# Sum of squares for the FFN norms and the second mixer norm as two fp32r matmuls over a high/low split, with ACT, DVE and PE handing the halves on

A Trainium2 kernel in raw Bass, reviewed for correctness before it was run.

## The reference

~~~python
import math
import jax, jax.numpy as jnp
from jax import lax
import numpy as np
D_MODEL = 1024
BATCH = 1
SEQ = 512
DEPTH = 2
N_MEM = 256
NORM_EPS = 1e-6
ROPE_THETA = 500000.0
HEAD_DIM = 64
ROT_DIM = HEAD_DIM // 4
BLOCK = 128
LRU_WIDTH = D_MODEL
LRU_HEADS = 4
LRU_HEAD_DIM = LRU_WIDTH // LRU_HEADS
CONV_WIDTH = 4
LRU_C = 8.0
B_HEADS = 8
B_WIDTH = B_HEADS * HEAD_DIM
DILATED_PATTERN = ((128, 1), (512, 4), (2048, 16))
C_HEADS = 16
C_KV_HEADS = 2
C_WINDOW = 128
C_Q_WIDTH = C_HEADS * HEAD_DIM
C_KV_WIDTH = C_KV_HEADS * HEAD_DIM
C_QKV = C_Q_WIDTH + 2 * C_KV_WIDTH
XA_HEADS = 4
XA_HEAD_DIM = 128
XA_WIDTH = XA_HEADS * XA_HEAD_DIM
D_FF = -(-8 * D_MODEL // (3 * 256)) * 256
AB_IN = 2 * LRU_WIDTH + 3 * B_WIDTH
AB_SPLITS = (LRU_WIDTH, 2 * LRU_WIDTH, 2 * LRU_WIDTH + B_WIDTH, 2 * LRU_WIDTH + 2 * B_WIDTH)
AB_OUT = LRU_WIDTH + B_WIDTH
N_EVEN = (DEPTH + 1) // 2
N_ODD = DEPTH // 2
NEG = -1e30
kernel_name = "hybrid_rglru_dilated_swa_sink_block"
def rms_norm(x, g):
    xf = x.astype(jnp.float32)
    xf = xf * lax.rsqrt(jnp.mean(xf * xf, axis=-1, keepdims=True) + NORM_EPS)
    return (xf * g.astype(jnp.float32)).astype(x.dtype)
def rope_tables(L):
    inv = ROPE_THETA ** (-jnp.arange(0, ROT_DIM, 2, dtype=jnp.float32) / ROT_DIM)
    ang = jnp.arange(L, dtype=jnp.float32)[:, None] * inv[None, :]
    return jnp.cos(ang), jnp.sin(ang)
def partial_rope(x, cos, sin):
    half = ROT_DIM // 2
    cos = cos.astype(x.dtype)
    sin = sin.astype(x.dtype)
    x1 = x[..., :half]
    x2 = x[..., half:ROT_DIM]
    return jnp.concatenate([x1 * cos - x2 * sin, x2 * cos + x1 * sin, x[..., ROT_DIM:]], axis=-1)
def banded_attention(q, k, v, max_dist, sinks=None):
    Bsz, Hq, L, hd = q.shape
    Hkv = k.shape[1]
    G = Hq // Hkv
    nb = -(-L // BLOCK)
    Lp = nb * BLOCK
    pad = ((0, 0), (0, 0), (0, Lp - L), (0, 0))
    qb = jnp.pad(q, pad).reshape(Bsz, Hkv, G, nb, BLOCK, hd)
    kb = jnp.pad(k, pad).reshape(Bsz, Hkv, nb, BLOCK, hd)
    vb = jnp.pad(v, pad).reshape(Bsz, Hkv, nb, BLOCK, hd)
    def band(t):
        prev = jnp.pad(t, ((0, 0), (0, 0), (1, 0), (0, 0), (0, 0)))[:, :, :nb]
        return jnp.concatenate([prev, t], axis=3)
    kband, vband = band(kb), band(vb)
    s = jnp.einsum('bhgnqd,bhnkd->bhgnqk', qb, kband).astype(jnp.float32) * (hd ** -0.5)
    blk = jnp.arange(nb)[:, None, None]
    qpos = blk * BLOCK + jnp.arange(BLOCK)[None, :, None]
    kpos = (blk - 1) * BLOCK + jnp.arange(2 * BLOCK)[None, None, :]
    dist = qpos - kpos
    mask = (dist >= 0) & (dist <= max_dist) & (kpos >= 0)
    s = jnp.where(mask, s, NEG)
    m = jnp.max(s, axis=-1, keepdims=True)
    if sinks is not None:
        sk = sinks.astype(jnp.float32).reshape(1, Hkv, G, 1, 1, 1)
        m = jnp.maximum(m, sk)
        e = jnp.exp(s - m)
        den = jnp.sum(e, axis=-1, keepdims=True) + jnp.exp(sk - m)
    else:
        e = jnp.exp(s - m)
        den = jnp.sum(e, axis=-1, keepdims=True)
    p = e / den
    lse = (m + jnp.log(den))[..., 0]
    o = jnp.einsum('bhgnqk,bhnkd->bhgnqd', p.astype(v.dtype), vband)
    o = o.reshape(Bsz, Hq, Lp, hd)[:, :, :L]
    lse = lse.reshape(Bsz, Hq, Lp)[:, :, :L]
    return o, lse
def dilated_attention(q, k, v):
    Bsz, H, L, hd = q.shape
    outs, lses = [], []
    for window, d in DILATED_PATTERN:
        Ld = L // d
        def to_strided(t):
            return t.reshape(Bsz, H, Ld, d, hd).transpose(0, 1, 3, 2, 4).reshape(Bsz, H * d, Ld, hd)
        o, lse = banded_attention(to_strided(q), to_strided(k), to_strided(v), window // d)
        outs.append(o.reshape(Bsz, H, d, Ld, hd).transpose(0, 1, 3, 2, 4).reshape(Bsz, H, L, hd))
        lses.append(lse.reshape(Bsz, H, d, Ld).transpose(0, 1, 3, 2).reshape(Bsz, H, L))
    w = jax.nn.softmax(jnp.stack(lses, axis=0), axis=0)
    o = jnp.sum(w[..., None] * jnp.stack(outs, axis=0).astype(jnp.float32), axis=0)
    return o.astype(q.dtype)
def causal_depthwise_conv(x, w, b):
    L = x.shape[1]
    xp = jnp.pad(x, ((0, 0), (CONV_WIDTH - 1, 0), (0, 0)))
    y = b + xp[:, 0:L] * w[0]
    for tap in range(1, CONV_WIDTH):
        y = y + xp[:, tap:tap + L] * w[tap]
    return y
def block_diag_linear(x, w, b):
    Bsz, L, _ = x.shape
    xh = x.reshape(Bsz, L, LRU_HEADS, LRU_HEAD_DIM)
    y = jnp.einsum('blhi,hij->blhj', xh, w) + b
    return y.reshape(Bsz, L, LRU_WIDTH)
def rg_lru(x, wa, ba, wx, bx, lam):
    r = jax.nn.sigmoid(block_diag_linear(x, wa, ba).astype(jnp.float32))
    i = jax.nn.sigmoid(block_diag_linear(x, wx, bx).astype(jnp.float32))
    log_a = -LRU_C * r * jax.nn.softplus(-lam.astype(jnp.float32))
    a = jnp.exp(log_a)
    u = jnp.sqrt(-jnp.expm1(2.0 * log_a)) * (i * x.astype(jnp.float32))
    def combine(left, right):
        a1, b1 = left
        a2, b2 = right
        return a1 * a2, a2 * b1 + b2
    _, h = lax.associative_scan(combine, (a, u), axis=1)
    return h.astype(x.dtype)
def lru_dilated_mixer(h, cos, sin, w_in, conv_w, conv_b, wa, ba, wx, bx, lam, w_out):
    Bsz, L, _ = h.shape
    proj = h @ w_in
    x_br, y_br, q, k, v = jnp.split(proj, list(AB_SPLITS), axis=-1)
    rec = rg_lru(causal_depthwise_conv(x_br, conv_w, conv_b), wa, ba, wx, bx, lam) * jax.nn.gelu(y_br)
    def heads(t):
        return t.reshape(Bsz, L, B_HEADS, HEAD_DIM).transpose(0, 2, 1, 3)
    q = partial_rope(heads(q), cos, sin)
    k = partial_rope(heads(k), cos, sin)
    att = dilated_attention(q, k, heads(v)).transpose(0, 2, 1, 3).reshape(Bsz, L, B_WIDTH)
    return jnp.concatenate([rec, att], axis=-1) @ w_out
def swa_sink_mixer(h, cos, sin, w_qkv, b_qkv, sinks, w_out, b_out):
    Bsz, L, _ = h.shape
    proj = h @ w_qkv + b_qkv
    q, k, v = jnp.split(proj, [C_Q_WIDTH, C_Q_WIDTH + C_KV_WIDTH], axis=-1)
    q = partial_rope(q.reshape(Bsz, L, C_HEADS, HEAD_DIM).transpose(0, 2, 1, 3), cos, sin)
    k = partial_rope(k.reshape(Bsz, L, C_KV_HEADS, HEAD_DIM).transpose(0, 2, 1, 3), cos, sin)
    v = v.reshape(Bsz, L, C_KV_HEADS, HEAD_DIM).transpose(0, 2, 1, 3)
    o, _ = banded_attention(q, k, v, C_WINDOW - 1, sinks)
    return o.transpose(0, 2, 1, 3).reshape(Bsz, L, C_Q_WIDTH) @ w_out + b_out
def memory_cross_attention(h, mem_n, wq, wkv, wo):
    Bsz, L, _ = h.shape
    M = mem_n.shape[1]
    q = (h @ wq).reshape(Bsz, L, XA_HEADS, XA_HEAD_DIM)
    k, v = jnp.split(mem_n @ wkv, 2, axis=-1)
    k = k.reshape(Bsz, M, XA_HEADS, XA_HEAD_DIM)
    v = v.reshape(Bsz, M, XA_HEADS, XA_HEAD_DIM)
    s = jnp.einsum('blhd,bmhd->bhlm', q, k).astype(jnp.float32) * (XA_HEAD_DIM ** -0.5)
    p = jax.nn.softmax(s, axis=-1)
    o = jnp.einsum('bhlm,bmhd->blhd', p.astype(v.dtype), v).reshape(Bsz, L, XA_WIDTH)
    return o @ wo
def swiglu(h, w_gate_up, w_down):
    gate, up = jnp.split(h @ w_gate_up, 2, axis=-1)
    return (jax.nn.silu(gate) * up) @ w_down
def setup_inputs(seed: int = 0) -> dict:
    key = jax.random.key(seed)
    ks = jax.random.split(key, 32)
    f32 = jnp.float32
    def nrm(k, shape, fan_in):
        return jax.random.normal(k, shape, f32) * (fan_in ** -0.5)
    def gain(k, shape):
        return 1.0 + 0.02 * jax.random.normal(k, shape, f32)
    def small(k, shape):
        return 0.01 * jax.random.normal(k, shape, f32)
    a_c = jax.random.uniform(ks[8], (N_EVEN, LRU_WIDTH), f32, 0.9, 0.999)
    a0 = a_c ** (1.0 / LRU_C)
    lru_lambda = jnp.log(a0) - jnp.log1p(-a0)
    return {
        "x": jax.random.normal(ks[0], (BATCH, SEQ, D_MODEL), f32),
        "mem": jax.random.normal(ks[1], (BATCH, N_MEM, D_MODEL), f32),
        "mix_norm": gain(ks[2], (DEPTH, D_MODEL)),
        "ab_w_in": nrm(ks[3], (N_EVEN, D_MODEL, AB_IN), D_MODEL),
        "lru_conv_w": nrm(ks[4], (N_EVEN, CONV_WIDTH, LRU_WIDTH), CONV_WIDTH),
        "lru_conv_b": small(ks[5], (N_EVEN, LRU_WIDTH)),
        "lru_wa": nrm(ks[6], (N_EVEN, LRU_HEADS, LRU_HEAD_DIM, LRU_HEAD_DIM), LRU_HEAD_DIM),
        "lru_ba": small(ks[7], (N_EVEN, LRU_HEADS, LRU_HEAD_DIM)),
        "lru_wx": nrm(ks[9], (N_EVEN, LRU_HEADS, LRU_HEAD_DIM, LRU_HEAD_DIM), LRU_HEAD_DIM),
        "lru_bx": small(ks[10], (N_EVEN, LRU_HEADS, LRU_HEAD_DIM)),
        "lru_lambda": lru_lambda,
        "ab_w_out": nrm(ks[11], (N_EVEN, AB_OUT, D_MODEL), AB_OUT),
        "c_w_qkv": nrm(ks[12], (N_ODD, D_MODEL, C_QKV), D_MODEL),
        "c_b_qkv": small(ks[13], (N_ODD, C_QKV)),
        "c_sinks": 0.5 * jax.random.normal(ks[14], (N_ODD, C_HEADS), f32),
        "c_w_out": nrm(ks[15], (N_ODD, C_Q_WIDTH, D_MODEL), C_Q_WIDTH),
        "c_b_out": small(ks[16], (N_ODD, D_MODEL)),
        "xa_norm": gain(ks[17], (DEPTH, D_MODEL)),
        "xa_mem_norm": gain(ks[18], (DEPTH, D_MODEL)),
        "xa_wq": nrm(ks[19], (DEPTH, D_MODEL, XA_WIDTH), D_MODEL),
        "xa_wkv": nrm(ks[20], (DEPTH, D_MODEL, 2 * XA_WIDTH), D_MODEL),
        "xa_wo": nrm(ks[21], (DEPTH, XA_WIDTH, D_MODEL), XA_WIDTH),
        "ffn_norm": gain(ks[22], (DEPTH, D_MODEL)),
        "ffn_w_gate_up": nrm(ks[23], (DEPTH, D_MODEL, 2 * D_FF), D_MODEL),
        "ffn_w_down": nrm(ks[24], (DEPTH, D_FF, D_MODEL), D_FF),
        "final_norm": gain(ks[25], (D_MODEL,)),
    }
def reference(x, mem, mix_norm, ab_w_in, lru_conv_w, lru_conv_b, lru_wa, lru_ba, lru_wx, lru_bx,
              lru_lambda, ab_w_out, c_w_qkv, c_b_qkv, c_sinks, c_w_out, c_b_out, xa_norm,
              xa_mem_norm, xa_wq, xa_wkv, xa_wo, ffn_norm, ffn_w_gate_up, ffn_w_down, final_norm):
    cos, sin = rope_tables(x.shape[1])
    h = x
    for layer in range(DEPTH):
        j = layer // 2
        hn = rms_norm(h, mix_norm[layer])
        if layer % 2 == 0:
            h = h + lru_dilated_mixer(hn, cos, sin, ab_w_in[j], lru_conv_w[j], lru_conv_b[j],
                                      lru_wa[j], lru_ba[j], lru_wx[j], lru_bx[j], lru_lambda[j],
                                      ab_w_out[j])
        else:
            h = h + swa_sink_mixer(hn, cos, sin, c_w_qkv[j], c_b_qkv[j], c_sinks[j],
                                   c_w_out[j], c_b_out[j])
        h = h + memory_cross_attention(rms_norm(h, xa_norm[layer]), rms_norm(mem, xa_mem_norm[layer]),
                                       xa_wq[layer], xa_wkv[layer], xa_wo[layer])
        h = h + swiglu(rms_norm(h, ffn_norm[layer]), ffn_w_gate_up[layer], ffn_w_down[layer])
    return rms_norm(h, final_norm)
_drawn_inputs = setup_inputs
def setup_inputs(seed=0):
    import zlib
    import numpy as np
    out = dict(_drawn_inputs(seed))
    spreads = {}
    factors = {'mix_norm': 4.425,
     'lru_ba': 8.0,
     'lru_bx': 8.0,
     'c_b_qkv': 6.196,
     'c_sinks': 24.403,
     'c_b_out': 18.15,
     'xa_norm': 8.0,
     'xa_mem_norm': 8.0,
     'ffn_norm': 2.81,
     'final_norm': 7.865}
    for name, (base, spread) in spreads.items():
        noise = np.random.default_rng([zlib.crc32(name.encode()), seed]).standard_normal(out[name].shape)
        drawn = base * np.exp(spread * noise) if base else spread * noise
        out[name] = __import__('jax').numpy.asarray(drawn.astype(out[name].dtype))
    for name, factor in factors.items():
        out[name] = (out[name] * factor).astype(out[name].dtype)
    return out
~~~

## The kernel before

This version passed the check below.

Parts that the change does not touch are left out, as marked.

~~~python
import concourse.bass as bass
from concourse import mybir
from contextlib import ExitStack
F32 = mybir.dt.float32
F32R = mybir.dt.float32r
ALU = mybir.AluOpType
ACT = mybir.ActivationFunctionType
AX = mybir.AxisListType
P = 128
T = 512
D = 1024
DB = D // P
TB = T // P
M = 256
MB = M // P
LRU_HEADS = 4
B_HEADS = 8
C_HEADS = 16
HD = 64
XH = 4
D_FF = 2816
EPS = 1e-6
LRU_C = 8.0
CONV = 4
NEG = -1e30
BANK = 512
SLOTS = 4
CHUNK = (12, 10)
STAGES = [("in_x", 2, 4), ("in_q", 1, 4), ("gates", 4, 1), ("in_k", 1, 4),
# ... lines 30 to 32 left out
        STAGES += [("qkv_q0", 1, 4), ("qkv_kv", 1, 2), ("window", 2, 4), ("out1", 2, 4)]
    STAGES += [(f"xq{_l}", 1, 4), (f"xattn{_l}", 2, 2), (f"xo{_l}", 2, 2),
               (f"up{_l}0", CHUNK[0] // 2, 4), (f"down{_l}0", 2, CHUNK[0] // 2),
               (f"up{_l}1", CHUNK[1] // 2, 4), (f"down{_l}1", 2, CHUNK[1] // 2)]
GROUP0, UNIT0, GROUPS = {}, {}, {}
_g = _u = 0
for _n, _ng, _nu in STAGES:
    GROUP0[_n], UNIT0[_n], GROUPS[_n] = _g, _u, _ng
    _g += _ng
    _u += _ng * _nu
UNITS = _u
LAST_BY_TOKEN = 3
OUT0_ROWS = (4, 0, 1, 2, 3, 5)
STEPS, Y_UNITS = 12, 8
PAIRS, Q_UNITS = C_HEADS // 2, 4
PACKS = ((0, 1, 2, 8), (3, 4, 5), (6, 7))
PACK0 = 64
SPREAD1 = (PACK0 + 176, PACK0 + 48, 32)
ROT = HD // 4
NORMS = ("mix0", "xa0", "ffn0", "mix1", "xa1", "ffn1")
NORM = {n: i for i, n in enumerate(NORMS)}
COL = {}
_c = 0
for _n, _w in [(f"g_{n}", DB) for n in NORMS] + [("g_mem0", DB), ("g_mem1", DB), ("conv_w", CONV * DB), ("conv_b", DB),
                                                ("ba", DB), ("bx", DB), ("lam", DB), ("b_qkv", 10), ("b_out", DB),
                                                ("sinks", C_HEADS), ("eps", 1)]:
    COL[_n] = _c
    _c += _w
NCOL = _c
FIRST_TURN = {2: 2, 4: 3, 6: 4, 7: 5}
WARM = 18
QUARTERS = 4
def split_turns(second, end):
    if end - second == 2:
        return {-1: end, 2: end + 1, 3: end + 2, 5: end + 3, 7: end + 4, DB: end + 6}
    return {-1: second + 3, 0: min(second + 4, end + 2), 1: min(second + 5, end + 2), 2: min(second + 6, end + 2),
            3: end + 2, 5: end + 3, 7: end + 4, DB: end + 6}
def xattn_plan():
    return dict(scores=[(i, 0, M, M * i) for i in range(TB)], reduces=[(0, TB, M)], probs=[(M * i, M) for i in range(TB)],
                turns=[(M * i + P * j, BANK * j + P * i) for j in range(MB) for i in range(TB)],
                t_width=MB * BANK, values=[(j, BANK * j, 0, T, j == 0) for j in range(MB)], width=TB * M)
def window_plan():
    chunks = ((0, 1), (2, 3))
# ... lines 76 to 78 left out
    blocks = [[(i, j, start[i] + P * (j - first[i])) for i in c for j in range(first[i], i + 1)] for c in chunks]
    return dict(chunks=chunks, first=first, wide=wide, start=start, base=[start[c[0]] for c in chunks], blocks=blocks,
                c_wide=[P * len(b) for b in blocks], width=sum(wide))
def mixer_plan():
    chunks = ((0, 1), (2,), (3,))
    start = [P * i * (i + 1) // 2 for i in range(TB)]
    blocks = [[(i, j, start[i] + P * j) for i in c for j in range(i + 1)] for c in chunks]
    return dict(chunks=chunks, start=start, base=[start[c[0]] for c in chunks], blocks=blocks,
                c_wide=[P * len(b) for b in blocks], width=10 * P)
def trunk(nc, x, mem, w_in, w_gates, w_out0, w_qkv, w_out1, xa_wq, xa_wkv, xa_wo, w_gate_up, w_down,
          vectors, gains, mask0, mask1, rope_cos, rope_sin, identity, out):
    ctx = ExitStack()
    with ctx:
        base = 16512
        top = [base]
        def at(name, shape, dt, offset):
            return nc.alloc_sbuf_tensor_at(name, shape, dt, offset=offset)
        def zone(nbytes):
            top[0] += nbytes
# ... lines 98 to 133 left out
        k1 = at("k1", [P, 2, T], F32, z_k)
        m1 = at("m1", [P, 2 * TB * P], F32, z_k + 4096)
        rope0 = [at(f"rope0_{i}", [P, T], F32, z_fh + 2048 * (8 + i)) for i in range(2)]
        pack0 = [at(f"pack0_{i}", [P, T], F32, o) for i, o in enumerate((z_fh + 2048 * 11, z_fl + 2048 * 8))]
        m0 = at("m0", [P, TB * P], F32, z_fl + 2048 * 11)
        v0 = at("v0", [P, TB, 512], F32, z_v)
        k1_in = at("k1_in", [P, T], F32, z_v)
        v1_t = at("v1_t", [P, T], F32, z_v + 2048)
        v1 = at("v1", [P, TB, P], F32, z_v + 4096)
        mk = at("mk", [P, XH, M], F32, z_mk)
        mv = at("mv", [P, MB, 512], F32, z_mv)
        gate_i = at("gate_i", [P, 2, T], F32, z_mk)
        lru_d = at("lru_d", [P, 4, T], F32, z_mk)
        y_in = at("y_in", [P, 2, T], F32, z_mv)
        gain = at("gain", [P, D], F32, z_x + 8192)
        row_sq = at("row_sq", [P, 2 * TB, BANK], F32, z_zh)
        y_out = at("y_out", [P, TB, D], F32, z_zl)
        sq = at("sq", [P, 2, T], F32, z_const)
        acc = at("acc", [P, T], F32, z_const + 4096)
        rstd = at("rstd", [P, T], F32, z_const + 6144)
        ident = at("ident", [P, P], F32, z_const + 8192)
        ones = at("ones", [P, P], F32, z_const + 8704)
        vec = at("vec", [P, NCOL], F32, z_const + 9216)
        z_small = z_const + 9216 + (4 * NCOL + 31) // 32 * 32
        small = at("small", [P, 8 * 8], F32, z_small)
        neg_sinks = at("neg_sinks", [P, C_HEADS], F32, z_small + 32)
        root = at("root", [P, 1], F32, z_small + 4640)
        stat = at("stat", [P, 3, 6, TB], F32, z_small + 256)
        cos_t = at("cos_t", [P, T], F32, z_small + 544)
        sin_t = at("sin_t", [P, T], F32, z_small + 2592)
        rms_tok = at("rms_tok", [P, 2 * TB], F32, z_small + 4672)
        stat0 = at("stat0", [P, 3, 5, 2 * TB], F32, z_small + 4704)
        mem_rstd = at("mem_rstd", [P, M], F32, z_small + 5184)
        rms_q = at("rms_q", [P, 2 * TB], F32, z_small + 6208)
        assert z_small + 6240 <= nc.sbuf_usable_end, (z_small + 6240, nc.sbuf_usable_end)
        ps = ctx.enter_context(nc.psum_tensor("ps", [P, 8, BANK], F32))
        flat = ps[:, :, :].rearrange("p b n -> p (b n)")
        def bank(group, m):
            return (group % 2) * 4 + m
        def sem(name):
            return ctx.enter_context(nc.semaphore(name))
        def v(name, m=0, n=1):
            return vec[:, COL[name] + m:COL[name] + m + n]
        s_ident, s_vec, s_rope, s_mask = [sem(n) for n in ("s_ident", "s_vec", "s_rope", "s_mask")]
        s_x = [sem(f"s_x_quarter{i}") for i in range(QUARTERS)]
        s_mem = sem("s_mem")
        s_raw = [sem(f"s_raw{i}") for i in range(SLOTS)]
        s_begun = sem("s_weight_begun")
        s_hi = sem("s_weight_hi")
        s_lo = sem("s_weight_lo")
        s_used = sem("s_weight_used")
        s_free = [sem("s_banks_free0"), sem("s_banks_free1")]
        s_done = {n: sem(f"s_done_{n}") for n, _, _ in STAGES if n[:2] not in ("up", "do") and "attn" not in n and n not in ("mixer", "window")}
        s_done |= {n: sem(f"s_done_{n}") for n in ("down00", "down01", "down10")}
        s_ff = sem("s_ff_tiles")
        s_ff_gate, s_ff_silu, s_ff_up = sem("s_ff_gate"), sem("s_ff_silu"), sem("s_ff_up")
        s_ff_prod, s_ff_hi, s_ff_lo = sem("s_ff_prod"), sem("s_ff_hi"), sem("s_ff_lo")
        s_h = sem("s_h")
        s_sq = sem("s_sq")
        s_acc = sem("s_acc")
        s_zh = sem("s_z_hi")
        s_zl = sem("s_z_lo")
        s_sum = sem("s_sum")
        s_rms = sem("s_rms")
        s_tok_sum, s_tok_rms, s_tok = sem("s_token_sum"), sem("s_token_rms"), sem("s_token_rstd")
        s_qk = sem("s_qk_scaled")
        s_rstd = sem("s_rstd")
        s_dve, s_act = sem("s_dve_chain"), sem("s_act_chain")
        s_const = sem("s_const")
        s_xp, s_c0, s_xc = sem("s_x_scaled"), sem("s_conv_first"), sem("s_conv")
        s_xch, s_xcl = sem("s_conv_hi"), sem("s_conv_lo")
        s_y_done, s_y, s_yg = sem("s_y_done"), sem("s_y_scaled"), sem("s_gelu")
        s_sp_e, s_sp = sem("s_exp_lambda"), sem("s_softplus")
        s_gate, s_gx = sem("s_gate_i"), sem("s_gated_input")
        s_at, s_lq, s_ls = sem("s_decay"), sem("s_one_minus_a2"), sem("s_input_scale")
        s_rec, s_rech, s_recl = sem("s_rec"), sem("s_rec_hi"), sem("s_rec_lo")
        s_v0 = sem("s_v0")
        s_qkv1, s_qkv1b, s_q1_done = sem("s_qkv1"), sem("s_qkv1_biased"), sem("s_q1_done")
        s_pack, s_spread = [sem(f"s_pack{i}") for i in range(3)], [sem(f"s_spread{i}") for i in range(3)]
        s_rot = sem("s_packs_rotated")
        s_v1p, s_v1 = sem("s_v1_turned"), sem("s_v1")
        s_ms, s_mem_sum = sem("s_mem_rms"), sem("s_mem_sum")
# ... lines 216 to 221 left out
        ATTN = {}
        for name in ("xattn0", "xattn1"):
# ... lines 224 to 228 left out
            homes = [z_turned, z_turned + 8 * a["t_width"], z_x]
            a["prob_th"] = [at(f"prob_th_{name}{i}", [P, a["t_width"]], F32R, o) for i, o in enumerate(homes)]
            a["prob_tl"] = [at(f"prob_tl_{name}{i}", [P, a["t_width"]], F32R, o + 4 * a["t_width"]) for i, o in enumerate(homes)]
            assert z_turned + 16 * a["t_width"] <= z_raw
            for s in ("scores", "max", "read", "exp", "rden", "prob", "turned", "pt", "head", "o_hi", "o_lo",
# ... lines 234 to 489 left out
        def _(pe):
# ... lines 491 to 497 left out
            def group(g_static, g, u0_static, u0, units, rhs, done, n=T, before=None, hook=None, first=0, last=None,
                      attention_told=False, only=False, hook_at=None):
                for j in range(first, units if last is None else last):
# ... lines 501 to 507 left out
                    half = (u0_static + j) % SLOTS
                    for x_, (m, kk) in enumerate(order):
                        k = 2 * j + kk
                        if before and m == 0:
# ... lines 512 to 519 left out
            def stage(name, units, rhs, done, ready=None, norm=None, first=0):
                g0, u0, ng = GROUP0[name], UNIT0[name], GROUPS[name]
                hook = (lambda: (memory_sum if norm == "mem" else norm_sum)(norm, g0 + 1)) if norm else None
                group(g0, g0, u0, u0, units, rhs, done, before=ready, hook=hook, first=first, only=ng == 1,
                      hook_at={"mix0": (3, 2), "mem": (3, 4)}.get(norm))
                if norm == "mem":
                    pe.wait_ge(s_ms, 7)
                elif norm and ng > 1:
                    pe.wait_ge(s_rms, NORM[norm] + 1)
                if norm == "mix0":
                    pe.wait_ge(s_tok_rms, 1)
                rest, at_g, at_u = ng - 1, g0 + 1, u0 + units
                def body(i):
                    for s in range(2):
                        group(at_g + s, at_g + s + 2 * i, at_u + units * s, at_u + units * s + 2 * units * i,
                              units, rhs, done)
                if 2 * units % SLOTS == 0:
                    if rest // 2:
                        loop(pe, rest // 2, body)
                    if rest % 2:
                        group(at_g + rest - 1, at_g + rest - 1, at_u + units * (rest - 1),
                              at_u + units * (rest - 1), units, rhs, done)
                else:
                    for s in range(rest):
                        group(at_g + s, at_g + s, at_u + units * s, at_u + units * s, units, rhs, done)
            def ahead(name, units, rhs, done, ready, told=True):
                g0, u0 = GROUP0[name], UNIT0[name]
                return lambda j: group(g0, g0, u0, u0, units, rhs, done, before=ready, first=j, last=j + 1,
                                       attention_told=told)
            def norm_sum(norm, g):
                pe.wait_ge(s_acc, NORM[norm] + 1)
                if g >= 2:
                    pe.wait_ge(s_free[g % 2], free_needed(g))
                if norm == "mix0":
                    for t in range(TB):
                        ins = pe.matmul(ps[:, bank(g, 2), t:t + 1], acc[:, t * P:(t + 1) * P], ones[:, 0:1],
                                        start=True, stop=True)
                    ins.then_inc(s_tok_sum, 1)
                if norm[:2] == "xa":
                    for t in range(TB):
                        ins = pe.matmul(ps[:, bank(g, 3), t:t + 1], acc[:, t * P:(t + 1) * P], ones[:, 0:1],
                                        start=True, stop=True)
                    ins.then_inc(s_sum, 1)
                    return
                pe.matmul(ps[:, bank(g, 3), :], ones[:], acc[:], start=True, stop=True).then_inc(s_sum, 1)
            def memory_sum(norm, g):
                pe.wait_ge(s_ms, 5)
                pe.wait_ge(s_free[g % 2], free_needed(g))
                pe.matmul(ps[:, bank(g, 2), 0:M], ones[:], mem_rstd[:], start=True, stop=True)
                for t in range(MB):
                    ins = pe.matmul(ps[:, bank(g, 3), t:t + 1], mem_rstd[:, t * P:(t + 1) * P], ones[:, 0:1],
                                    start=True, stop=True)
                ins.then_inc(s_mem_sum, 1)
            def z(k):
                return z_hi[:, k, :], z_lo[:, k, :]
            def f(k):
                return f_hi[:, k, :], f_lo[:, k, :]
            def z_ready(norm):
                return lambda k: pe.wait_ge(s_zl, NORM[norm] * DB + k + 1)
            def attention(a, l, fill, next_unit):
                g = GROUP0[a["name"]]
                pe.wait_ge(s_free[g % 2], free_needed(g))
                def scores(n):
                    if n == 0:
                        pe.wait_ge(s_xl, 8 * l + 2)
# ... lines 585 to 588 left out
                    for i, k0_, nk, c in a["scores"]:
                        o = flat[:, b0 + c:b0 + c + nk]
                        qh, ql = qx_hi[:, n, i * P:(i + 1) * P], qx_lo[:, n, i * P:(i + 1) * P]
                        kh, kl = mk_hi[:, n, k0_:k0_ + nk], mk_lo[:, n, k0_:k0_ + nk]
                        ins = pe.matmul(o, qh, kh, start=True, stop=False)
                        if n == 0 and i == 0:
                            ins.then_inc(s_used, 1)
                        pe.matmul(o, qh, kl, start=False, stop=False)
                        ins = pe.matmul(o, ql, kh, start=False, stop=True)
                    ins.then_inc(a["s_scores"], 1)
                def turns(n):
# ... lines 600 to 658 left out
            def memory_values(l, j, tiles=range(MB)):
# ... lines 660 to 663 left out
                for t in tiles:
# ... lines 665 to 673 left out
                    if j == 3:
                        ins.then_inc(a["s_filler"], 1)
            pe.wait_ge(s_const, 1)
            def warm(count):
                for _ in range(count):
# ... lines 679 to 788 left out
            for l in (0, 1):
                if l:
                    stage("qkv_q0", 4, z, s_done["qkv_q0"], ready=z_ready("mix1"), norm="mix1")
                    pe.wait_ge(s_rms, NORM["mix1"] + 1)
                    g, u0 = GROUP0["qkv_kv"], UNIT0["qkv_kv"]
                    pe.wait_ge(s_free[g % 2], free_needed(g))
# ... lines 795 to 987 left out
        def _(dve):
# ... lines 989 to 991 left out
            def low_part(u, u_static):
                slot = u_static % SLOTS
                dve.wait_ge(s_hi, u + 1)
                dve.tensor_tensor(w_lo[:, slot], raw[:, slot], w_hi[:, slot].bitcast(F32), ALU.subtract).then_inc(s_lo, 1)
            def low_to(u1):
                for u in range(told[0], min(u1, UNITS)):
                    low_part(u, u)
                told[0] = max(told[0], min(u1, UNITS))
            def residual(norm, done, bias=None, group0=0, norm_next=True, units=()):
                turn = split_turns(*units) if done else {}
                def low(m):
                    dve.wait_ge(s_zh, NORM[norm] * DB + m + 1)
                    dve.scalar_tensor_tensor(z_lo[:, m, :], h[:, m, :], v(f"g_{norm}", m), z_hi[:, m, :].bitcast(F32),
                                             ALU.mult, ALU.subtract).then_inc(s_zl, 1)
                    dve.wait_ge(s_sq, NORM[norm] * DB + m + 1)
                    if m == 0:
                        ins = dve.tensor_copy(acc[:], sq[:, 0, :])
                    else:
                        ins = dve.tensor_tensor(acc[:], acc[:], sq[:, m % 2, :], ALU.add)
                    if m == DB - 1:
                        ins.then_inc(s_acc, 1)
                    else:
                        link(ins)
                if done:
                    low_to(turn[-1])
                for m in range(DB if done else 0):
                    dve.wait_ge(done, m + 1)
                    b = bank(group0 + m // 4, m % 4)
                    if bias:
                        ins = dve.scalar_tensor_tensor(h[:, m, :], ps[:, b, :], v(bias, m), h[:, m, :], ALU.add, ALU.add)
                    else:
                        ins = dve.tensor_tensor(h[:, m, :], ps[:, b, :], h[:, m, :], ALU.add)
                    link(ins)
                    dve.nop().then_inc(s_free[b // 4], 1)
                    if norm_next:
                        dve.nop().then_inc(s_h, 1)
                        if m:
                            low(m - 1)
                    low_to(turn.get(m, 0))
                if norm_next:
                    for m in range(DB - 1 if done else 0, DB):
                        low(m)
                        if not done:
                            low_to(FIRST_TURN.get(m, 0))
                if done:
                    low_to(turn[DB])
            def one_over_rms(norm):
                dve.wait_ge(s_rms, NORM[norm] + 1)
                if norm[:2] == "xa":
                    link(dve.reciprocal(rms_q[:, TB:], rms_q[:, TB:]))
                    dve.tensor_scalar(rms_q[:, 0:TB], rms_q[:, TB:], P ** -0.5, None, ALU.mult).then_inc(s_rstd, 1)
                else:
                    dve.reciprocal(rstd[:], sq[:, 0, :]).then_inc(s_rstd, 1)
                dve.wait_ge(s_rstd, NORM[norm] + 1)
            def scaled(dst, g, m, done, count, free=1):
                dve.wait_ge(done, count)
                b = bank(g, m)
                link(dve.tensor_tensor(dst, ps[:, b, :], rstd[:], ALU.mult))
                dve.nop().then_inc(s_free[b // 4], free)
            def rotate(rows, tmp, tiles):
                r = slice(0, 32 * tiles)
                swap = list(range(8, 16)) + list(range(8)) + list(range(24, 32)) + list(range(16, 24))
                link(dve.stream_shuffle(tmp[0][r, :], rows[r, :], swap))
                dve.tensor_tensor(tmp[1][r, :], rows[r, :], cos_t[r, :], ALU.mult)
                link(dve.tensor_tensor(tmp[0][r, :], tmp[0][r, :], sin_t[r, :], ALU.mult))
                dve.tensor_tensor(rows[r, :], tmp[1][r, :], tmp[0][r, :], ALU.add).then_inc(s_rot, 1)
            def memory_squares():
                dve.wait_ge(s_ms, 4)
# ... lines 1060 to 1066 left out
            def memory_low(l, tiles=range(DB)):
                for m in tiles:
                    dve.wait_ge(s_mh, DB * l + m + 1)
                    dve.scalar_tensor_tensor(mem_lo[l][:, m, :], (mem_x0, mem_x1)[l][:, m, :], v(f"g_mem{l}", m),
                                             mem_hi[l][:, m, :].bitcast(F32), ALU.mult, ALU.subtract).then_inc(s_ml, 1)
            def keys_scaled(a):
                for n in range(XH):
# ... lines 1074 to 1076 left out
            def keys_low(l):
                for b in range(2):
                    dve.wait_ge(s_xh, 8 * l + b + 1)
                    dve.tensor_tensor(mk_lo[:, 2 * b:2 * b + 2, :], mk[:, 2 * b:2 * b + 2, :],
                                      mk_hi[:, 2 * b:2 * b + 2, :].bitcast(F32), ALU.subtract).then_inc(s_xl, 1)
            def values_low(a, l, t):
                dve.wait_ge(s_xh, 8 * l + 6 + t + 1)
                dve.scalar_tensor_tensor(mv_lo[:, t, :], ps[:, a["o_banks"][t], :], small[:, t:t + 1],
                                         mv_hi[:, t, :].bitcast(F32), ALU.mult, ALU.subtract).then_inc(s_xl, 1)
            def query_low(l, t):
                g = GROUP0[f"xq{l}"]
                dve.wait_ge(s_xh, 8 * l + 2 + t + 1)
                dve.tensor_tensor(qx_lo[:, t, :], ps[:, bank(g, t), :], qx_hi[:, t, :].bitcast(F32), ALU.subtract).then_inc(s_xl, 1)
            def output(a, tile, k):
                dve.wait_ge(a["s_o_hi"], tile + 1)
                dve.tensor_tensor(f_lo[:, k, :], ps[:, a["o_banks"][tile % 2], :], f_hi[:, k, :].bitcast(F32),
                                  ALU.subtract).then_inc(a["s_o_lo"], 1)
            def attention(a, l):
                u0 = UNIT0[a["name"]]
# ... lines 1096 to 1107 left out
                def turned(n):
                    if n >= 3:
                        dve.wait_ge(a["s_head"], n - 2)
                    for half in range(2):
                        dve.wait_ge(s_pth, 2 * XH * l + 2 * n + half + 1)
                        c, t0 = slice(BANK * half, BANK * (half + 1)), (a["bank"](4) + half) * BANK
                        dve.tensor_tensor(a["prob_tl"][n % 3][:, c], flat[:, t0:t0 + BANK],
                                          a["prob_th"][n % 3][:, c].bitcast(F32), ALU.subtract).then_inc(a["s_pt"], 1)
                keys_low(l)
                for t in range(4):
# ... lines 1118 to 1125 left out
                maxima(2)
                low_to(u0 + 4)
                maxima(3)
                turned(0)
                denominator(2)
                low_to(u0 + 5)
                turned(1)
                denominator(3)
                values_low(a, l, 0)
                values_low(a, l, 1)
                turned(2)
                output(a, 0, 0)
                low_to(u0 + 6)
                output(a, 1, 1)
                turned(3)
                low_to(u0 + 7)
                output(a, 2, 2)
                low_to(u0 + 8)
                output(a, 3, 3)
                dve.wait_ge(a["s_o_lo"], XH)
                dve.nop().then_inc(s_free[(GROUP0[a["name"]] + 1) % 2], 4)
            dve.memset(ones[:], 1.0).then_inc(s_const, 1)
            for b in range(2):
                link(dve.memset(xpad[b][:, 0:CONV - 1], 0.0))
            dve.wait_ge(s_vec, 16)
            lam, S = v("lam", 0, DB), [small[:, 8 * i:8 * i + 8] for i in range(8)]
            link(dve.scalar_tensor_tensor(S[1], lam, -1.0, lam, ALU.mult, ALU.max))
            link(dve.tensor_scalar(S[1], S[1], -1.0, None, ALU.mult))
            dve.nop().then_inc(s_sp_e, 1)
            low_to(1)
            residual("mix0", None)
            memory_squares()
            one_over_rms("mix0")
            dve.wait_ge(s_tok_rms, 1)
            dve.reciprocal(rms_tok[:, TB:], rms_tok[:, 0:TB]).then_inc(s_tok, 1)
            def conv(m):
                dve.wait_ge(s_c0, m + 1)
                for tap in range(1, CONV):
                    ins = dve.scalar_tensor_tensor(xc[:, m, :], xpad[m % 2][:, tap:tap + T],
                                                   v("conv_w", tap * DB + m), xc[:, m, :], ALU.mult, ALU.add)
                    if tap < CONV - 1:
                        link(ins)
                ins.then_inc(s_xc, 1)
            def conv_low(m):
                dve.wait_ge(s_xch, m + 1)
                dve.tensor_tensor(f_lo[:, m, :], xc[:, m, :], f_hi[:, m, :].bitcast(F32), ALU.subtract).then_inc(s_xcl, 1)
            for m0_ in (0, 4):
                for i in range(6):
# ... lines 1174 to 1235 left out
            def rec_low(m):
                dve.wait_ge(s_rech, m + 1)
                dve.tensor_tensor(f_lo[:, m, :], xc[:, m, :], f_hi[:, m, :].bitcast(F32), ALU.subtract).then_inc(s_recl, 1)
            mx_unit = UNIT0["mixer"]
            dve.wait_ge(s_mask, 16)
# ... lines 1241 to 1316 left out
            for l in (0, 1):
                if l:
# ... lines 1319 to 1327 left out
                    def rotate_pack(g):
                        dve.wait_ge(s_pack[g], (PACK0 if g < 2 else 0) + 16 * len(PACKS[g]))
                        rotate(pack[g % 2], rope1, len(PACKS[g]))
                    def window_maxima(p, c):
# ... lines 1332 to 1449 left out
                for c in range(2):
# ... lines 1451 to 1454 left out
                    def ff_group(i, s, g_static):
# ... lines 1456 to 1473 left out
                        for p in range(2):
                            tile = bass.ds(4 * i + (2 * s + p), 1)
                            dve.wait_ge(s_ff_hi, 2 * n + p + 1)
                            dve.tensor_tensor(f_lo[:, tile, :], ff_u[:, p:p + 1, :], f_hi[:, tile, :].bitcast(F32),
                                              ALU.subtract).then_inc(s_ff_lo, 1)
                        dve.wait_ge(s_ff_lo, 2 * n + 2)
                        low_next(2)
# ... lines 1481 to 1490 left out
                    if (l, c) != (1, 1):
                        residual("mix1", s_done[f"down{l}{c}"], group0=GROUP0[f"down{l}{c}"], norm_next=c == 1,
                                 units=(down0 + CHUNK[c] // 2, down0 + CHUNK[c]))
            last_g, last_u = GROUP0["down11"], UNIT0["down11"]
# ... lines 1495 to 1505 left out
                dve.wait_ge(s_rstd, len(NORMS) + t + 1)
                dve.scalar_tensor_tensor(y_out[:, t, BANK:], ps[:, bank(last_g + 1, t), :], small[:, 16 + t:17 + t],
                                         gain[:, BANK:], ALU.mult, ALU.mult).then_inc(s_fin_o[1], 1)
        @block.scalar
        def _(act):
            def residual(norm):
                def high(dst, m):
                    act.activation(dst[:, m, :], h[:, m, :], ACT.Identity, scale=v(f"g_{norm}", m)).then_inc(s_zh, 1)
                if norm != "mix0":
                    act.activation(root[:], v("eps"), ACT.Sqrt)
                for m in range(DB):
                    if norm == "mix0":
                        act.wait_ge(s_x[m // 2], 16)
                    else:
                        act.wait_ge(s_h, (NORM[norm] - 1) * DB + m + 1)
                    high(z_hi, m)
                    if m >= 2:
                        act.wait_ge(s_zl, NORM[norm] * DB + m)
                    act.activation(sq[:, m % 2, :], h[:, m, :], ACT.Square).then_inc(s_sq, 1)
                if norm == "mix0":
                    memory_squares()
                act.wait_ge(s_sum, NORM[norm] + 1)
                if norm == "mix0":
                    act.wait_ge(s_tok_sum, 1)
                    act.activation(rms_tok[:, 0:TB], ps[:, bank(GROUP0["in_x"] + 1, 2), 0:TB], ACT.Sqrt, bias=v("eps"),
                                   scale=1.0 / D).then_inc(s_tok_rms, 1)
                if norm[:2] == "xa":
                    act.activation(rms_q[:, TB:], ps[:, rms_bank[norm], 0:TB], ACT.Sqrt, bias=v("eps"),
                                   scale=1.0 / D).then_inc(s_rms, 1)
                    return
                act.activation(sq[:, 0, :], ps[:, rms_bank[norm], :], ACT.Sqrt, bias=v("eps"),
                               scale=1.0 / D).then_inc(s_rms, 1)
            rms_bank = {"mix0": bank(GROUP0["in_x"] + 1, 3), "mix1": bank(GROUP0["qkv_q0"] + 1, 3)}
            for l in (0, 1):
                rms_bank[f"xa{l}"] = bank(GROUP0[f"xq{l}"] + 1, 3)
                rms_bank[f"ffn{l}"] = bank(GROUP0[f"up{l}0"] + 1, 3)
            def memory_squares():
                act.wait_ge(s_mem, 16)
                for b in range(4):
                    act.activation(mem_sq[:, 2 * b:2 * b + 2, :].rearrange("p a n -> p (a n)"),
                                   mem_x0[:, 2 * b:2 * b + 2, :].rearrange("p a n -> p (a n)"), ACT.Square).then_inc(s_ms, 1)
            def memory_root():
                act.wait_ge(s_mem_sum, 1)
# ... lines 1549 to 1556 left out
            def output(a, tile, k):
                act.wait_ge(a["s_head"], tile + 1)
                act.activation(f_hi[:, k, :], ps[:, a["o_banks"][tile % 2], :], ACT.Copy).then_inc(a["s_o_hi"], 1)
            def attention(a, l):
                def exps(n):
# ... lines 1562 to 1565 left out
                    s0 = BANK * (a["bank"](0) + 2 * (n % 2))
                    for i, (c, w) in enumerate(a["probs"]):
                        ins = act.activation(a["prob"][n % 3][:, c:c + w], flat[:, s0 + c:s0 + c + w], ACT.Exp,
                                             bias=st[:, 1, i:i + 1], scale=rms_q[:, i:i + 1], accum_out=st[:, 2, i:i + 1])
# ... lines 1570 to 1572 left out
                def turned(n):
# ... lines 1574 to 1576 left out
                    for half in range(2):
                        t0 = (a["bank"](4) + half) * BANK
                        act.activation(a["prob_th"][n % 3][:, BANK * half:BANK * (half + 1)], flat[:, t0:t0 + BANK],
                                       ACT.Copy).then_inc(s_pth, 1)
                def values_high(t):
                    act.wait_ge(a["s_filler"], t + 1)
                    act.activation(mv_hi[:, t, :], ps[:, a["o_banks"][t], :], ACT.Copy, scale=small[:, t:t + 1]).then_inc(s_xh, 1)
                act.activation(root[:], v("eps"), ACT.Exp)
                act.wait_ge((mx, wn)[l]["s_filled"], XH)
                for b in range(2):
                    act.activation(mk_hi[:, 2 * b:2 * b + 2, :].rearrange("p a n -> p (a n)"),
                                   mk[:, 2 * b:2 * b + 2, :].rearrange("p a n -> p (a n)"), ACT.Copy).then_inc(s_xh, 1)
                name, g = f"xq{l}", GROUP0[f"xq{l}"]
                for t in range(4):
                    act.wait_ge(s_done[name], t + 1)
                    act.activation(qx_hi[:, t, :], ps[:, bank(g, t), :], ACT.Copy).then_inc(s_xh, 1)
                exps(0)
                exps(1)
# ... lines 1595 to 1608 left out
            act.dma_start(ident[:], identity).then_inc(s_ident, 16)
            act.wait_ge(s_const, 1)
            act.activation(root[:], ones[:, 0:1], ACT.Sqrt)
            act.wait_ge(s_vec, 16)
            residual("mix0")
            memory_high(0)
            for m0_ in (0, 4):
                for i in range(5):
# ... lines 1617 to 1621 left out
                    if i >= 1:
                        act.wait_ge(s_xc, m)
                        act.activation(f_hi[:, m - 1, :], xc[:, m - 1, :], ACT.Copy).then_inc(s_xch, 1)
            memory_root()
            act.wait_ge(s_sp_e, 1)
# ... lines 1627 to 1672 left out
            def rec_high(m):
                act.wait_ge(s_rec, m + 1)
                act.activation(f_hi[:, m, :], xc[:, m, :], ACT.Copy).then_inc(s_rech, 1)
            def mixer_exps(s):
                p, c = divmod(s, 3)
# ... lines 1678 to 1684 left out
            def mixer_copied(p, e, c):
# ... lines 1686 to 1692 left out
                act.activation(mx["prob_t"][n][:, c0:c0 + w], ps[:, mx["t_banks"][(3 * n + c) % 2], 0:w],
                               ACT.Copy).then_inc(mx["s_pt_act"], 1)
            for s in range(STEPS + 5):
                if output_of(s) is not None:
# ... lines 1697 to 1710 left out
            for l in (0, 1):
                if l:
# ... lines 1713 to 1742 left out
                    def window_copied(p, e):
# ... lines 1744 to 1748 left out
                        act.activation(wn["prob_t"][n][:, c0:c0 + w], ps[:, wn["t_banks"][1], 0:w],
                                       ACT.Copy).then_inc(wn["s_pt_act"], 1)
                    def q_biased(t):
                        n = t + 1 if t < 4 else t + 3
# ... lines 1753 to 1766 left out
                    act.activation(v1[:, :, :].rearrange("p a n -> p (a n)"), ps[:, wn["t_banks"][0], :],
                                   ACT.Copy).then_inc(s_v1, 1)
                    q_biased(4)
                    q_biased(5)
# ... lines 1771 to 1817 left out
                for c in range(2):
                    n0 = (D_FF // P * l + sum(CHUNK[:c])) // 2
                    def ff_group(i, s):
# ... lines 1821 to 1824 left out
                        for p in range(2):
                            act.wait_ge(s_ff_prod, 2 * n + p + 1)
                            act.activation(f_hi[:, bass.ds(4 * i + (2 * s + p), 1), :], ff_u[:, p:p + 1, :],
                                           ACT.Copy).then_inc(s_ff_hi, 1)
                    groups = CHUNK[c] // 2
                    def body(i):
# ... lines 1831 to 1856 left out
def tables():
# ... lines 1858 to 1869 left out
    mask1 = np.tile(pair, (1, TB)).astype(np.float32)
# ... lines 1871 to 1874 left out
    cos16, sin16 = np.tile(cos, (P // (rot // 2), 1)), np.tile(np.concatenate([-sin, sin]), (P // rot, 1))
# ... lines 1876 to 1878 left out
def kernel(**inputs):
# ... lines 1880 to 1903 left out
    args = {k: nc.dram_tensor(f"in_{k}", w.shape, mybir.dt.from_np(w.dtype), kind="ExternalInput").ap()
            for k, w in arrays.items()}
    out = nc.dram_tensor("out", (T, D), F32, kind="ExternalOutput").ap()
# ... lines 1907 to 1910 left out
~~~

## The change

For the norms `ffn0`, `mix1` and `ffn1`, the cross-partition sum of squares changes from one fp32 matmul of `ones` by `acc` to two fp32r matmuls over a rounded part and its remainder. ACT rounds `acc` into `acc_hi`, DVE writes the remainder `acc_lo`, and PE accumulates both in one PSUM bank. The halves need no new SBUF: `acc_hi` takes the idle bytes of `rstd` and `acc_lo` replaces `acc` in place. Two new semaphores, `s_ach` and `s_acl`, order the hand-offs and are counted by the norm's position in `SPLIT`.

~~~diff
--- before.py
+++ after.py
@@ -50,8 +50,9 @@
 SPREAD1 = (PACK0 + 176, PACK0 + 48, 32)
 ROT = HD // 4
 NORMS = ("mix0", "xa0", "ffn0", "mix1", "xa1", "ffn1")
 NORM = {n: i for i, n in enumerate(NORMS)}
+SPLIT = {n: i for i, n in enumerate(("ffn0", "mix1", "ffn1"))}
 COL = {}
 _c = 0
 for _n, _w in [(f"g_{n}", DB) for n in NORMS] + [("g_mem0", DB), ("g_mem1", DB), ("conv_w", CONV * DB), ("conv_b", DB),
                                                 ("ba", DB), ("bx", DB), ("lam", DB), ("b_qkv", 10), ("b_out", DB),
@@ -151,9 +152,10 @@
         sq = at("sq", [P, 2, T], F32, z_const)
         acc = at("acc", [P, T], F32, z_const + 4096)
         rstd = at("rstd", [P, T], F32, z_const + 6144)
         ident = at("ident", [P, P], F32, z_const + 8192)
-        ones = at("ones", [P, P], F32, z_const + 8704)
+        ones_r = at("ones_r", [P, P], F32R, z_const + 8704)
+        ones = ones_r[:].bitcast(F32)
         vec = at("vec", [P, NCOL], F32, z_const + 9216)
         z_small = z_const + 9216 + (4 * NCOL + 31) // 32 * 32
         small = at("small", [P, 8 * 8], F32, z_small)
         neg_sinks = at("neg_sinks", [P, C_HEADS], F32, z_small + 32)
@@ -164,8 +166,9 @@
         rms_tok = at("rms_tok", [P, 2 * TB], F32, z_small + 4672)
         stat0 = at("stat0", [P, 3, 5, 2 * TB], F32, z_small + 4704)
         mem_rstd = at("mem_rstd", [P, M], F32, z_small + 5184)
         rms_q = at("rms_q", [P, 2 * TB], F32, z_small + 6208)
+        acc_hi, acc_lo = at("acc_hi", [P, T], F32R, z_const + 6144), at("acc_lo", [P, T], F32R, z_const + 4096)
         assert z_small + 6240 <= nc.sbuf_usable_end, (z_small + 6240, nc.sbuf_usable_end)
         ps = ctx.enter_context(nc.psum_tensor("ps", [P, 8, BANK], F32))
         flat = ps[:, :, :].rearrange("p b n -> p (b n)")
         def bank(group, m):
@@ -190,8 +193,9 @@
         s_ff_prod, s_ff_hi, s_ff_lo = sem("s_ff_prod"), sem("s_ff_hi"), sem("s_ff_lo")
         s_h = sem("s_h")
         s_sq = sem("s_sq")
         s_acc = sem("s_acc")
+        s_ach, s_acl = sem("s_acc_hi"), sem("s_acc_lo")
         s_zh = sem("s_z_hi")
         s_zl = sem("s_z_lo")
         s_sum = sem("s_sum")
         s_rms = sem("s_rms")
@@ -546,9 +550,12 @@
                 g0, u0 = GROUP0[name], UNIT0[name]
                 return lambda j: group(g0, g0, u0, u0, units, rhs, done, before=ready, first=j, last=j + 1,
                                        attention_told=told)
             def norm_sum(norm, g):
-                pe.wait_ge(s_acc, NORM[norm] + 1)
+                if norm in SPLIT:
+                    pe.wait_ge(s_acl, SPLIT[norm] + 1)
+                else:
+                    pe.wait_ge(s_acc, NORM[norm] + 1)
                 if g >= 2:
                     pe.wait_ge(s_free[g % 2], free_needed(g))
                 if norm == "mix0":
                     for t in range(TB):
@@ -559,8 +566,12 @@
                     for t in range(TB):
                         ins = pe.matmul(ps[:, bank(g, 3), t:t + 1], acc[:, t * P:(t + 1) * P], ones[:, 0:1],
                                         start=True, stop=True)
                     ins.then_inc(s_sum, 1)
+                    return
+                if norm in SPLIT:
+                    pe.matmul(ps[:, bank(g, 3), :], ones_r[:], acc_hi[:], start=True, stop=False)
+                    pe.matmul(ps[:, bank(g, 3), :], ones_r[:], acc_lo[:], start=False, stop=True).then_inc(s_sum, 1)
                     return
                 pe.matmul(ps[:, bank(g, 3), :], ones[:], acc[:], start=True, stop=True).then_inc(s_sum, 1)
             def memory_sum(norm, g):
                 pe.wait_ge(s_ms, 5)
@@ -1034,8 +1045,11 @@
                         if not done:
                             low_to(FIRST_TURN.get(m, 0))
                 if done:
                     low_to(turn[DB])
+                if norm in SPLIT:
+                    dve.wait_ge(s_ach, SPLIT[norm] + 1)
+                    dve.tensor_tensor(acc_lo[:], acc[:], acc_hi[:].bitcast(F32), ALU.subtract).then_inc(s_acl, 1)
             def one_over_rms(norm):
                 dve.wait_ge(s_rms, NORM[norm] + 1)
                 if norm[:2] == "xa":
                     link(dve.reciprocal(rms_q[:, TB:], rms_q[:, TB:]))
@@ -1143,9 +1157,9 @@
                 low_to(u0 + 8)
                 output(a, 3, 3)
                 dve.wait_ge(a["s_o_lo"], XH)
                 dve.nop().then_inc(s_free[(GROUP0[a["name"]] + 1) % 2], 4)
-            dve.memset(ones[:], 1.0).then_inc(s_const, 1)
+            dve.memset(ones, 1.0).then_inc(s_const, 1)
             for b in range(2):
                 link(dve.memset(xpad[b][:, 0:CONV - 1], 0.0))
             dve.wait_ge(s_vec, 16)
             lam, S = v("lam", 0, DB), [small[:, 8 * i:8 * i + 8] for i in range(8)]
@@ -1523,8 +1537,11 @@
                         act.wait_ge(s_zl, NORM[norm] * DB + m)
                     act.activation(sq[:, m % 2, :], h[:, m, :], ACT.Square).then_inc(s_sq, 1)
                 if norm == "mix0":
                     memory_squares()
+                if norm in SPLIT:
+                    act.wait_ge(s_acc, NORM[norm] + 1)
+                    act.activation(acc_hi[:], acc[:], ACT.Copy).then_inc(s_ach, 1)
                 act.wait_ge(s_sum, NORM[norm] + 1)
                 if norm == "mix0":
                     act.wait_ge(s_tok_sum, 1)
                     act.activation(rms_tok[:, 0:TB], ps[:, bank(GROUP0["in_x"] + 1, 2), 0:TB], ACT.Sqrt, bias=v("eps"),
~~~

## The check

The check is the build for the chip, then a run in the instruction-level simulator with its race detector on. The run must end, and the outputs must be finite and agree with the reference within bounds. The ways it can end:

A. it passes
B. a data race: two accesses to the same memory (SBUF, PSUM or DRAM) that nothing orders, a PSUM bank conflict among them
C. a semaphore race: a wait that different increments can meet, or an increment or clear that is not ordered with a wait and can change what the wait sees
D. deadlock or hang: instructions wait on each other for ever, whether the build finds the cycle, the simulator stops, or the run times out
E. NaN or inf turns up in an output or on the way
F. wrong values: finite, but they differ from the reference by more than the check allows
G. a read of memory that was never written or still holds another tile's data, or an access out of bounds
H. the build refuses the kernel: no space, an operand or instruction that the hardware rules do not allow, or a check of the builder such as low-precision accumulation
I. the chip stops the program with an error

## The review, before the run

**Call sites against the new waits (least trusted).** The new DVE tail stands at body level of `residual`:
`if norm in SPLIT: dve.wait_ge(s_ach, SPLIT[norm] + 1)`.
It does not test `norm_next`. The FFN loop calls `residual("mix1", s_done[f"down{l}{c}"], ..., norm_next=c == 1, ...)` for every `(l, c) != (1, 1)`. So `(0,0)`, `(0,1)` and `(1,0)` all pass the name `"mix1"`, and two of them only add a partial down projection to `h`.

Counts at the `(0,0)` call:
- `SPLIT["mix1"]` is 1, so DVE waits for `s_ach >= 2`.
- `s_ach` is 1 at that point, from `ffn0`.
- The second increment is in ACT's `residual("mix1")`, behind `act.wait_ge(s_acc, NORM[norm] + 1)`, that is `s_acc >= 4`.
- `s_acc` rises only in `low(DB - 1)`, which runs only under `norm_next`. After `mix0`, `xa0` and `ffn0` it is 3.
- ACT's `residual("mix1")` also needs `s_h >= (3-1)*8 + 1 = 17`. `s_h` is 16 after `xa0` and `ffn0`, and the `(0,0)` call adds none.

The missing `s_h` and `s_acc` increments come from the `(0,1)` call, later in the stalled DVE stream. ACT meanwhile needs DVE's work for the second FFN chunk. No other engine increments `s_ach` in the code shown, so DVE and ACT wait on each other.

Without that stall the counts would still be off. `s_acl` would rise on five calls, while `norm_sum` expects three, at values 1, 2 and 3. The `(0,0)` and `(1,0)` calls would also subtract from a stale `acc`.

**`acc_hi` over `rstd`.** ACT writes `acc_hi` after `s_acc`, which follows the earlier DVE reads of `rstd` in `scaled`. DVE next writes `rstd` in `one_over_rms`, after `s_rms`. That follows `s_sum` from the second matmul, and matmuls finish in program order. Safe.

**`acc_lo` over `acc`.** DVE waits for `s_ach`, so ACT has finished reading `acc`. That chain also passes through `s_acc`, so the last unlinked add to `acc` is complete. The subtract is elementwise on identical addresses. The next `tensor_copy(acc[:], ...)` follows `one_over_rms`, hence the PE read. Safe.

**PE reads.** `pe.wait_ge(s_acl, ...)` covers `acc_lo` directly and `acc_hi` through ACT, `s_ach`, then DVE. The `s_free` wait for the bank is kept.

**PSUM flags.** The pair uses `start=True, stop=False`, then `start=False, stop=True`, on one full bank. The PSUM page of the Trainium skill has the first matmul clear the written bits and the next accumulate. Safe.

**Later position of the release.** `s_acl` comes after `low_to(turn[DB])`, which reaches `end + 6`. With four slots that should need PE past units `end` and `end + 1`. The default hook position is not shown; at the end of the four-unit first group this holds for `ffn0`. It is a second, smaller hang risk.

**Build rules.** `ones` becomes an AP, and slices such as `ones[:, 0:1]` remain valid. `acc_hi` and `acc_lo` are produced with F32R outputs, as `f_hi` and `f_lo` are. The one new form is `ones_r`, filled by a memset through an F32 bitcast and then read as fp32r. A builder that requires a rounding producer could object, although 1.0 is exact.

**Numerics.** High plus remainder keeps nearly the whole fp32 value, and the weight of one is exact. Nothing here should exceed the bound.

**Uninitialised reads.** In `ffn0`, both halves are written before PE reads them. Addresses remain inside the constants zone.

Chances: A 3%, B 2%, C 1%, D 86%, E 1%, F 1%, G 1%, H 5%, I 0%.

Forecast: D

## The result

The version deadlocked.

~~~text
DeadlockException: Deadlock detected!
simulate(): machine quiescent with 42 timeline(s) still parked — deadlock:
  core 0 I-10271: parked on SemWait { wait: SyncWait { sync_type: semaphore, id: 136, ant_name: Some("s_ff_gate"), wait_mode: sem_ge_reg, wait_value: None, wait_reg: Some("Activation_tmp_10268") }, receive_overhead_ns: 8 }
  core 0 I-10273: parked on DeviceAcquire { device: Engine { engine: Activation, component: WAIT_STAGE }, role: OTHER, parts: DeviceParts { mask: 65535, mode: 0 } }
  core 0 I-10962: parked on SemWait { wait: SyncWait { sync_type: semaphore, id: 116, ant_name: Some("s_weight_used"), wait_mode: sem_ge_reg, wait_value: None, wait_reg: Some("SP_tmp_438") }, receive_overhead_ns: 0 }
  core 0 I-4053: parked on DeviceAcquire { device: Engine { engine: PE, component: WAIT_STAGE }, role: OTHER, parts: DeviceParts { mask: 65535, mode: 0 } }
  core 0 I-4053: parked on SemWait { wait: SyncWait { sync_type: semaphore, id: 115, ant_name: Some("s_weight_lo"), wait_mode: sem_ge_reg, wait_value: None, wait_reg: Some("PE_tmp_4050") }, receive_overhead_ns: 29 }
  core 0 I-4054: parked on DeviceAcquire { device: Engine { engine: PE, component: WAIT_STAGE }, role: OTHER, parts: DeviceParts { mask: 65535, mode: 0 } }
  core 0 I-4055: parked on DeviceAcquire { device: Engine { engine: PE, component: WAIT_STAGE }, role: OTHER, parts: DeviceParts { mask: 65535, mode: 0 } }
  core 0 I-4056: parked on DeviceAcquire { device: Engine { engine: PE, component: WAIT_STAGE }, role: OTHER, parts: DeviceParts { mask: 65535, mode: 0 } }
  core 0 I-4057: parked on DeviceAcquire { device: Engine { engine: PE, component: WAIT_STAGE }, role: OTHER, parts: DeviceParts { mask: 65535, mode: 0 } }
  core 0 I-4058: parked on DeviceAcquire { device: Engine { engine: PE, component: WAIT_STAGE }, role: OTHER, parts: DeviceParts { mask: 65535, mode: 0 } }
  core 0 I-4059: parked on DeviceAcquire { device: Engine { engine: PE, component: WAIT_STAGE }, role: OTHER, parts: DeviceParts { mask: 65535, mode: 0 } }
  core 0 I-4060: parked on DeviceAcquire { device: Engine { engine: PE, component: WAIT_STAGE }, role: OTHER, parts: DeviceParts { mask: 65535, mode: 0 } }
  core 0 I-4066: parked on DeviceAcqui
~~~

## The repair

A later version passed the same check. Against the failing version:

~~~diff
--- before.py
+++ after.py
@@ -1038,23 +1038,23 @@
                         dve.nop().then_inc(s_h, 1)
                         if m:
                             low(m - 1)
                     low_to(turn.get(m, 0))
                 if norm_next:
                     for m in range(DB - 1 if done else 0, DB):
                         low(m)
                         if not done:
                             low_to(FIRST_TURN.get(m, 0))
+                if norm_next and norm in SPLIT:
+                    dve.wait_ge(s_ach, SPLIT[norm] + 1)
+                    dve.tensor_tensor(acc_lo[:], acc[:], acc_hi[:].bitcast(F32), ALU.subtract).then_inc(s_acl, 1)
                 if done:
                     low_to(turn[DB])
-                if norm in SPLIT:
-                    dve.wait_ge(s_ach, SPLIT[norm] + 1)
-                    dve.tensor_tensor(acc_lo[:], acc[:], acc_hi[:].bitcast(F32), ALU.subtract).then_inc(s_acl, 1)
             def one_over_rms(norm):
                 dve.wait_ge(s_rms, NORM[norm] + 1)
                 if norm[:2] == "xa":
                     link(dve.reciprocal(rms_q[:, TB:], rms_q[:, TB:]))
                     dve.tensor_scalar(rms_q[:, 0:TB], rms_q[:, TB:], P ** -0.5, None, ALU.mult).then_inc(s_rstd, 1)
                 else:
                     dve.reciprocal(rstd[:], sq[:, 0, :]).then_inc(s_rstd, 1)
                 dve.wait_ge(s_rstd, NORM[norm] + 1)
             def scaled(dst, g, m, done, count, free=1):
~~~

## Why

**The fault.** The new DVE tail in `residual` is keyed on the norm's name alone:

`if norm in SPLIT:` / `dve.wait_ge(s_ach, SPLIT[norm] + 1)`

The name does not say that a norm follows. The FFN loop calls `residual("mix1", s_done[f"down{l}{c}"], ..., norm_next=c == 1, ...)` for `(0,0)`, `(0,1)` and `(1,0)`. The calls with `c == 0` only add a partial down projection to `h`.

**The counts at `(0,0)`.**
- DVE waits for `s_ach >= 2`, since `SPLIT["mix1"]` is 1. Only `ffn0` has raised it, so it stands at 1.
- The second increment is in ACT's `residual("mix1")`, behind `s_h >= (3-1)*8 + 1 = 17` and `s_acc >= 4`.
- `s_h` is 16 (`xa0` and `ffn0`, eight each) and `s_acc` is 3. Both rise only under `norm_next`.

**Code order.** In DVE's stream the waiter, the `(0,0)` call, comes first. The groups of FFN chunk 1 follow, and then the `(0,1)` call, which holds the missing `s_h` and `s_acc` increments. ACT's `residual("mix1")` cannot pass before those increments. So DVE waits for ACT's increment, and ACT's increment waits for later DVE instructions. The cycle does not depend on timing.

**The message.** ACT is parked on `s_ff_gate`, inside the FFN. It is therefore past `residual("ffn0")`, and that hand-off worked. PE is parked on `s_weight_lo`, which `low_part` on DVE raises: a stalled DVE produces no more low parts. SP is parked on `s_weight_used`; the increment shown for it is attached to a matmul, so it follows PE. The printed text is cut off and contains no DVE entry, so the wait on `s_ach` is derived from the code. The increments of `s_ff_gate` are in lines left out.

**The repair.** Two things change.

The condition becomes `if norm_next and norm in SPLIT:`. This is the cure. The partial calls no longer wait or subtract, and only `ffn0`, `mix1` after `down01`, and `ffn1` raise `s_acl`, to 1, 2 and 3. That is what `norm_sum` waits for. It also removes a fault behind the hang: five calls would have raised `s_acl`, two of them after subtracting from an `acc` that held no new sum. The repair does not merely quiet the check, because the outputs then agreed with the reference.

The block also moves ahead of `if done: low_to(turn[DB])`. The `(0,0)` deadlock does not need this: with the old condition at the new place, the same `s_ach >= 2` would be waited for. The move releases PE's sum before the remaining weight low parts, which are due up to `end + 6`. In the failing run `ffn0` got through with the late position. No run printed here has the new condition with the block left at its old place, so whether `mix1` or `ffn1` would have hung there is not settled.

The aliasing of `acc_hi` on `rstd` and `acc_lo` on `acc`, the `ones_r` bitcast and the two fp32r matmuls have nothing to do with the fault. They are unchanged in the passing version.

## On a chip

The program would hang on a chip too, because DVE waits for a semaphore value that ACT can bring about only after later instructions of DVE. This rests on the code and on the Trainium skill's page "Debugging Trainium Hangs", which names unsatisfiable semaphore waits as a cause of hangs; such a run would end in the runtime's execution timeout.

## The review in hindsight

The review was right in cause and letter. The deciding step was to list the callers of the changed function instead of reading its new tail alone: "So `(0,0)`, `(0,1)` and `(1,0)` all pass the name `"mix1"`". It then put numbers on the wait: `s_ach` 1 against 2, `s_acc` 3 against 4, `s_h` 16 against 17. With the missing increments placed later in DVE's own stream, no timing could save the version.

ACT's place in the tool's message, past `ffn0` and inside the FFN, agrees with that account.

The review also named the late position after `low_to(turn[DB])` as "a second, smaller hang risk". The failing run shows that `ffn0` passed with it, and the repair moved it all the same. For the other two norms no run printed here separates the two changes. The ranking of the two risks was sound.

## What to carry to other kernels

When a wait is added to a shared helper, list every call with its arguments and check that each one has a matching increment. A name passed as an argument may stand for different work at different calls. Write the semaphore's value next to the wait at each call, and trace the missing increment back to its engine: if it depends on later code of the waiting engine, the kernel hangs. Guard new hand-offs with the same flag that guards their producers, here `norm_next`.
